# Hybrid layer: gated recurrence, differential attention, cross-attention and output projection

A Trainium2 kernel in Tile, and a series of changes to it. Each change is traced through the code, then its result is given.

The kernel normalises and transposes the rows of `x` and `mem` and splits fp32 operands into F32R high and low parts. It projects them with three TensorE matmuls per product in `mm3`, over 16 column pairs and two passes of two 512-row chunks. ScalarE and VectorE evacuate PSUM, GpSimd takes part of the elementwise work, and queries, keys, values and gates go through DRAM tiles. The attention generator is advanced by `pump` calls inside the second projection pass and inside the first half of `out_proj`, so its `s_steps` and `t_steps` interleave with the projections. Tile derives all semaphores from reads and writes, and the `bufs` count of each tag limits how many tiles can be live.

## The inputs

The reference program's inputs, by name, type and shape:

~~~text
x: float32 [1, 2048, 1024]
mem: float32 [1, 256, 1024]
g_pre: float32 [1024]
g_mem: float32 [1024]
w_in: float32 [1024, 4096]
w_mem_kv: float32 [1024, 1024]
conv_w: float32 [4, 512]
conv_b: float32 [512]
w_rg_a: float32 [8, 64, 64]
b_rg_a: float32 [512]
w_rg_x: float32 [8, 64, 64]
b_rg_x: float32 [512]
lru_lambda: float32 [512]
lambda_q1: float32 [64]
lambda_k1: float32 [64]
lambda_q2: float32 [64]
lambda_k2: float32 [64]
g_subln: float32 [128]
w_out: float32 [1536, 1024]
g_post: float32 [1024]
~~~

## The kernel

This version passes the check below.

~~~python
import math
from contextlib import ExitStack
import concourse.bass as bass
import concourse.tile as tile
from concourse import mybir
from concourse._compat import with_exitstack
from concourse.masks import make_identity
F32 = mybir.dt.float32
F32R = mybir.dt.float32r
AF = mybir.ActivationFunctionType
ALU = mybir.AluOpType
AX = mybir.AxisListType
D = 1024
SEQ = 2048
KB = D // 128
CH = 512
NCH = SEQ // CH
NT = SEQ // 128
NMEM = 256
EPS = 1e-6
LAMBDA_INIT = 0.8 - 0.6 * math.exp(-0.3 * 0.0)
XA_SCALE = 128.0 ** -0.5
DA_SCALE = 0.125
NEG = -1e30
PAIRS = (
    [("qk", h, (8 + h, 12 + h)) for h in (0, 1)]
    + [("v", 0, (16, 17))]
    + [("qk", h, (8 + h, 12 + h)) for h in (2, 3)]
    + [("v", 1, (18, 19)), ("g", 0, (20, 21)), ("g", 1, (22, 23))]
    + [("xa", h, (28 + h, 24 + h)) for h in range(4)]
    + [("rg", b, (b, 4 + b)) for b in range(4)]
)
MEM_PAIRS = [(0, 1), (2, 3), (4, 5), (6, 7)]
V_GPRE, V_GMEM, V_CW, V_CB, V_BA, V_BX, V_LRU, V_SUB, V_N = 0, 8, 16, 32, 36, 40, 44, 48, 49
@with_exitstack
def hybrid_layer(
    ctx: ExitStack,
    tc: tile.TileContext,
    x: bass.AP,
    mem: bass.AP,
    w_in: bass.AP,
    w_mem: bass.AP,
    w_out: bass.AP,
    w_rg: bass.AP,
    vecs: bass.AP,
    lams: bass.AP,
    g_post: bass.AP,
    out: bass.AP,
):
    nc = tc.nc
    PS = bass.MemoryType.PSUM
    const = ctx.enter_context(tc.tile_pool(name="const", bufs=1))
    tiny = ctx.enter_context(tc.tile_pool(name="tiny", bufs=3))
    big = ctx.enter_context(tc.tile_pool(name="big", bufs=6))
    pe = ctx.enter_context(tc.tile_pool(name="pe", bufs=6))
    pw = ctx.enter_context(tc.tile_pool(name="pw", bufs=6))
    p4 = ctx.enter_context(tc.tile_pool(name="p4", bufs=8))
    pt_p = ctx.enter_context(tc.tile_pool(name="pt", bufs=2))
    praw = ctx.enter_context(tc.tile_pool(name="praw", bufs=3))
    p2 = ctx.enter_context(tc.tile_pool(name="p2", bufs=7))
    psM = ctx.enter_context(tc.tile_pool(name="psM", bufs=2, space=PS))
    psS = ctx.enter_context(tc.tile_pool(name="psS", bufs=3, space=PS))
    psO = ctx.enter_context(tc.tile_pool(name="psO", bufs=1, space=PS))
    psT = ctx.enter_context(tc.tile_pool(name="psT", bufs=2, space=PS))
    dr = ctx.enter_context(tc.tile_pool(name="dr", bufs=1, space=bass.MemoryType.DRAM))
    def f4(name, shape=(128, 1024), dt=F32, pool=p4):
        return pool.tile(list(shape), dt, tag="f4", name=name)
    def f2(name, shape=(128, 516), dt=F32):
        return p2.tile(list(shape), dt, tag="f2", name=name)
    def bigt(name, shape, dt=F32R):
        return big.tile(list(shape), dt, tag="big", name=name)
    def ps_m(name, shape=(128, 512)):
        return psM.tile(list(shape), F32, tag="M", name=name)
    def ps_s(name, shape=(128, 512)):
        return psS.tile(list(shape), F32, tag="S", name=name)
    def ps_o(name, shape=(128, 512)):
        return psO.tile(list(shape), F32, tag="O", name=name)
    def ps_t(name, shape=(128, 512)):
        return psT.tile(list(shape), F32, tag="T", name=name)
    def asf(ap):
        return ap.bitcast(F32)
    QD = [[[dr.tile([2, 128, CH], F32, name=f"QD{h}{w}{c}") for c in range(NCH)] for w in range(2)]
          for h in range(4)]
    VD = [[dr.tile([128, 2, 4, 128], F32, name=f"VD{h}{c}") for c in range(NCH)] for h in range(4)]
    GD = [[dr.tile([128, CH], F32, name=f"GD{h}{c}") for c in range(NCH)] for h in range(4)]
    YD = [[dr.tile([4, 128, 4, 128], F32, name=f"YD{g}{c}") for c in range(NCH)] for g in range(3)]
    ident = const.tile([128, 128], F32, name="ident")
    ones_r = const.tile([128, 128], F32R, name="ones_r")
    cmask = const.tile([128, 128], F32, name="cmask")
    vec = const.tile([128, V_N], F32, name="vec")
    lam_in = f2("lam_in", (128, 4, 64))
    lam_s = f2("lam_s", (128, 2, 64))
    sp = const.tile([128, 6, 4], F32, name="sp")
    nlam = const.tile([128, 1], F32, name="nlam")
    epsb = const.tile([128, 1], F32, name="epsb")
    nsp8 = const.tile([128, 4], F32, name="nsp8")
    nsp16 = const.tile([128, 4], F32, name="nsp16")
    gsub = const.tile([128, 1], F32, name="gsub")
    carry = const.tile([128, 4], F32, name="carry")
    halo = const.tile([128, 4, 3], F32, name="halo")
    def setup():
        nc.scalar.dma_start(vec, vecs)
        nc.scalar.dma_start(lam_in, lams.unsqueeze(0).to_broadcast([128, 4, 64]))
        make_identity(nc, ident)
        nc.gpsimd.memset(cmask, 0.0)
        nc.gpsimd.affine_select(
            out=cmask, in_=cmask, pattern=[[-1, 128]], compare_op=ALU.is_ge,
            fill=NEG, base=0, channel_multiplier=1)
        nc.vector.memset(epsb, EPS)
        nc.vector.tensor_scalar(ones_r, ident, 0.0, 1.0, op0=ALU.mult, op1=ALU.add)
    def setup2():
        s = lam_s
        d = sp[:, 0, 0:2]
        lv = lam_in.rearrange("p (a b) d -> p a b d", b=2)
        nc.vector.tensor_mul(s, lv[:, :, 0, :], lv[:, :, 1, :])
        nc.vector.tensor_reduce(out=d, in_=s, op=ALU.add, axis=AX.X)
        nc.scalar.activation(d, d, AF.Exp)
        nc.vector.tensor_sub(nlam, d[:, 1:2], d[:, 0:1])
        nc.vector.tensor_scalar_add(nlam, nlam, -LAMBDA_INIT)
        L = vec[:, V_LRU:V_LRU + 4]
        neg, ab, z, s1, s2, acc = (sp[:, i, :] for i in range(6))
        nc.vector.tensor_scalar_mul(neg, L, -1.0)
        nc.vector.tensor_max(ab, L, neg)
        nc.scalar.activation(z, ab, AF.Exp, scale=-1.0)
        nc.vector.tensor_scalar_add(s1, z, 2.0)
        nc.vector.reciprocal(s1, s1)
        nc.vector.tensor_mul(s1, s1, z)
        nc.vector.tensor_mul(s2, s1, s1)
        nc.vector.memset(acc, 2.0 / 15)
        for n in (13, 11, 9, 7, 5, 3, 1):
            nc.vector.tensor_mul(acc, acc, s2)
            nc.vector.tensor_scalar_add(acc, acc, 2.0 / n)
        nc.vector.tensor_mul(acc, acc, s1)
        nc.vector.tensor_scalar_max(neg, neg, 0.0)
        nc.vector.tensor_add(acc, acc, neg)
        nc.vector.tensor_scalar_mul(nsp8, acc, -8.0)
        nc.vector.tensor_scalar_mul(nsp16, acc, -16.0)
        nc.vector.tensor_scalar_mul(gsub, vec[:, V_SUB:V_SUB + 1], 1.0 - LAMBDA_INIT)
    clock = [0]
    pending = []
    def later(dt, fn):
        pending.append([clock[0] + dt, len(pending), fn])
    def tick():
        clock[0] += 1
        while True:
            due = [p for p in pending if p[0] <= clock[0]]
            if not due:
                return
            for p in due:
                pending.remove(p)
                p[2]()
    def flush():
        while pending:
            tick()
    def split_weight(raw, hi, lo):
        nc.vector.tensor_copy(hi, raw)
        nc.gpsimd.tensor_sub(lo, raw, asf(hi))
    def load_piece(src):
        raw = praw.tile([128, 512], F32, tag="raw", name="wraw")
        nc.sync.dma_start(raw, src)
        return raw
    def conv_piece(raw):
        w = f4("wp", (128, 2, 2, 256), F32R, pw)
        split_weight(raw, w[:, 0].rearrange("p a b -> p (a b)"), w[:, 1].rearrange("p a b -> p (a b)"))
        return w
    def mm3(o, wh, wl, xh, xl, first, last):
        nc.tensor.matmul(o, wh, xh, start=first, stop=False)
        nc.tensor.matmul(o, wl, xh, start=False, stop=False)
        nc.tensor.matmul(o, wh, xl, start=False, stop=last)
    def norm_rows(tiles):
        n = len(tiles)
        parts = len(tiles[0])
        ss = tiny.tile([128, n * parts], F32, tag="ss", name="ss")
        for i, ps in enumerate(tiles):
            for j, p in enumerate(ps):
                junk = f4("junk", pool=p4)
                nc.scalar.activation(junk[:, :p.shape[1]], p, AF.Square,
                                     accum_out=ss[:, i * parts + j:i * parts + j + 1])
        yield
        r = tiny.tile([128, n], F32, tag="rst", name="rst")
        if parts > 1:
            nc.vector.tensor_reduce(out=r, in_=ss.rearrange("p (a b) -> p a b", b=parts), op=ALU.add, axis=AX.X)
        else:
            nc.vector.tensor_copy(r, ss)
        nc.scalar.activation(r, r, AF.Sqrt, scale=1.0 / D, bias=epsb)
        nc.vector.reciprocal(r, r)
        for i, ps in enumerate(tiles):
            for p in ps:
                nc.vector.tensor_scalar_mul(p, p, r[:, i:i + 1])
        yield
    def transpose_norm(tiles, dst, gcol):
        n = len(tiles)
        half = tiles[0][0].shape[1]
        for kb in range(KB):
            t = ps_t("xt", (128, n, 128))
            j, off = divmod(kb * 128, half)
            for i in range(n):
                nc.tensor.transpose(t[:, i, :], tiles[i][j][:, off:off + 128], ident)
            tf = t.rearrange("p a b -> p (a b)")
            g = vec[:, gcol + kb:gcol + kb + 1]
            nc.scalar.activation(dst[0][:, kb, :], tf, AF.Copy, scale=g)
            nc.vector.scalar_tensor_tensor(dst[1][:, kb, :], tf, g, asf(dst[0][:, kb, :]),
                                           op0=ALU.mult, op1=ALU.subtract)
            yield
    def run(gen, n=None):
        k = 0
        for _ in gen:
            k += 1
            if n is not None and k >= n:
                return True
        return False
    def load_rows(src, n, name):
        ts = []
        for i in range(n):
            t = f4(name, pool=pe)
            nc.sync.dma_start(t, src[i * 128:(i + 1) * 128, :])
            ts.append([t])
        return ts
    def new_hnT(c):
        hnT[c] = [bigt(f"hnT{c}{l}", (128, KB, CH)) for l in range(2)]
    def prep_x(c, rows):
        yield from norm_rows(rows)
        yield from transpose_norm(rows, hnT[c], V_GPRE)
    hnT = {}
    setup()
    mrows = load_rows(mem, 2, "memx")
    mraw = [load_piece(w_mem[i]) for i in range(4)]
    new_hnT(0)
    xr0 = load_rows(x, 4, "xrow")
    mT = bigt("memT", (128, 2, KB, NMEM))
    memT = [mT[:, 0], mT[:, 1]]
    setup2()
    run(norm_rows(mrows))
    run(transpose_norm(mrows, memT, V_GMEM))
    kmh = f4("kmh", (128, 4, NMEM), F32R)
    kml = f4("kml", (128, 4, NMEM), F32R)
    vmh = f4("vmh", (128, 2, 512), F32R)
    vml = f4("vml", (128, 2, 512), F32R)
    gen0 = prep_x(0, xr0)
    wpc = [conv_piece(r) for r in mraw]
    nraw = []
    xr1 = None
    for p in range(4):
        for half in range(2):
            if p < 3:
                nraw.append(load_piece(w_mem[4 * (p + 1) + 2 * half]))
                nraw.append(load_piece(w_mem[4 * (p + 1) + 2 * half + 1]))
            else:
                nraw.append(load_piece(w_in[2 * half]))
                nraw.append(load_piece(w_in[2 * half + 1]))
            o = ps_m("kv", (128, 256))
            for kb in range(KB):
                w = wpc[kb // 2]
                if p < 2:
                    cs = slice(half * 128, half * 128 + 128)
                    mm3(o, w[:, 0, kb % 2, cs], w[:, 1, kb % 2, cs],
                        memT[0][:, kb, :], memT[1][:, kb, :], kb == 0, kb == KB - 1)
                else:
                    tk = slice(half * 128, half * 128 + 128)
                    mm3(o, memT[0][:, kb, tk], memT[1][:, kb, tk], w[:, 0, kb % 2, :], w[:, 1, kb % 2, :],
                        kb == 0, kb == KB - 1)
            if p < 2:
                hi, lo = kmh[:, 2 * p + half, :], kml[:, 2 * p + half, :]
            else:
                cs = slice((p - 2) * 256, (p - 2) * 256 + 256)
                hi, lo = vmh[:, half, cs], vml[:, half, cs]
            nc.scalar.copy(hi, o)
            nc.vector.tensor_sub(lo, o, asf(hi))
            if p == 1 and half == 0:
                xr1 = load_rows(x[512:1024, :], 4, "xrow")
            run(gen0, 2)
        wpc = [conv_piece(r) for r in nraw]
        nraw = []
    run(gen0)
    state = {}
    def ev_qk(h, c, which, o):
        t = f4("qkhl", (128, 2, CH), F32R)
        if which == 0:
            nc.scalar.activation(t[:, 0], o, AF.Copy, scale=DA_SCALE)
            nc.vector.scalar_tensor_tensor(t[:, 1], o, DA_SCALE, asf(t[:, 0]), op0=ALU.mult, op1=ALU.subtract)
        else:
            nc.scalar.copy(t[:, 0], o)
            nc.vector.tensor_sub(t[:, 1], o, asf(t[:, 0]))
        nc.sync.dma_start(QD[h][which][c].rearrange("l p t -> p l t"), asf(t))
    def ev_v(hp, c, half, o):
        t = f4("vhl", (128, 2, 2, 2, 128), F32R)
        ov = o.rearrange("p (t h d) -> p h t d", t=2, h=2)
        for hh in range(2):
            nc.scalar.copy(t[:, 0, hh], ov[:, hh])
            nc.vector.tensor_sub(t[:, 1, hh], ov[:, hh], asf(t[:, 0, hh]))
        for hh in range(2):
            nc.sync.dma_start(VD[2 * hp + hh][c][:, :, 2 * half:2 * half + 2, :], asf(t[:, :, hh]))
    def ev_g(hp, c, half, o):
        t = f2("gs", (128, CH))
        nc.scalar.activation(t, o, AF.Silu)
        nc.sync.dma_start(GD[2 * hp + half][c], t)
    def store_y(g, k, c, y):
        nc.sync.dma_start(YD[g][c][:, :, k, :].rearrange("t p k -> p t k"),
                          y.rearrange("p (t k) -> p t k", k=128))
    def ev_xa(h, c, which, o):
        if which == 0:
            sg = f2("xag", (128, CH))
            nc.scalar.activation(sg, o, AF.Silu)
            state["xag"] = sg
            return
        sg = state.pop("xag")
        q = f4("xaq", (128, 2, CH), F32R)
        nc.scalar.copy(q[:, 0], o)
        nc.vector.tensor_sub(q[:, 1], o, asf(q[:, 0]))
        later(1, lambda: xa_s(h, c, q, sg))
    def xa_s(h, c, q, sg):
        P = f4("xap", (128, 4, 256))
        nm = tiny.tile([128, 4], F32, tag="xam", name="xam")
        l = tiny.tile([128, 4], F32, tag="xal", name="xal")
        for j in range(2):
            s = ps_s("xas", (128, 2, 256))
            for b in range(2):
                i = 2 * j + b
                ts = slice(i * 128, i * 128 + 128)
                mm3(s[:, b, :], q[:, 0, ts], q[:, 1, ts], kmh[:, h, :], kml[:, h, :], True, True)
            js = slice(2 * j, 2 * j + 2)
            nc.vector.tensor_reduce(out=nm[:, js], in_=s, op=ALU.max, axis=AX.X)
            nc.vector.tensor_scalar_mul(nm[:, js], nm[:, js], -XA_SCALE)
            for b in range(2):
                i = 2 * j + b
                nc.scalar.activation(P[:, i, :], s[:, b, :], AF.Exp, scale=XA_SCALE,
                                     bias=nm[:, i:i + 1], accum_out=l[:, i:i + 1])
        nc.vector.reciprocal(l, l)
        for i in range(4):
            nc.gpsimd.tensor_scalar(P[:, i, :], P[:, i, :], l[:, i:i + 1], 1.0, op0=ALU.mult, op1=ALU.mult)
        later(1, lambda: xa_t(h, c, P, sg))
    def xa_t(h, c, P, sg):
        pt = []
        for m in range(2):
            t = ps_t("xat")
            for i in range(4):
                nc.tensor.transpose(t[:, i * 128:(i + 1) * 128], P[:, i, m * 128:(m + 1) * 128], ident)
            hl = f4("xapt", (128, 2, CH), F32R)
            hi, lo = hl[:, 0, :], hl[:, 1, :]
            nc.scalar.copy(hi, t)
            nc.vector.tensor_sub(lo, t, asf(hi))
            pt.append((hi, lo))
        later(1, lambda: xa_v(h, c, pt, sg))
    def xa_v(h, c, pt, sg):
        o = ps_s("xao")
        es = slice(h * 128, h * 128 + 128)
        for m in range(2):
            mm3(o, vmh[:, m, es], vml[:, m, es], pt[m][0], pt[m][1], m == 0, m == 1)
        nc.vector.tensor_mul(sg, o, sg)
        store_y(2, h, c, sg)
    def rg_weights():
        raw = f4("rgraw", (128, 1024))
        nc.sync.dma_start(raw, w_rg)
        state["rgh"] = f4("rgh", (128, 4, 2, 128), F32R)
        state["rgl"] = f4("rgl", (128, 4, 2, 128), F32R)
        split_weight(raw, state["rgh"].rearrange("p a b c -> p (a b c)"),
                     state["rgl"].rearrange("p a b c -> p (a b c)"))
    def ev_rg(b, c, which, o):
        if which == 0:
            xr = f2("xr")
            if c == 0:
                nc.gpsimd.memset(xr[:, 0:3], 0.0)
            else:
                nc.gpsimd.tensor_copy(xr[:, 0:3], halo[:, b, :])
            nc.scalar.copy(xr[:, 3:515], o)
            if c < NCH - 1:
                nc.gpsimd.tensor_copy(halo[:, b, :], xr[:, 512:515])
            xc = f2("xc")
            cw = V_CW + 4 * b
            nc.vector.tensor_scalar(xc[:, 0:CH], xr[:, 0:CH], vec[:, cw:cw + 1], vec[:, V_CB + b:V_CB + b + 1],
                                    op0=ALU.mult, op1=ALU.add)
            for k in range(1, 4):
                nc.vector.scalar_tensor_tensor(xc[:, 0:CH], xr[:, k:k + CH], vec[:, cw + k:cw + k + 1],
                                               xc[:, 0:CH], op0=ALU.mult, op1=ALU.add)
            xh = f4("xchl", (128, 2, CH), F32R)
            nc.vector.tensor_copy(xh[:, 0], xc[:, 0:CH])
            nc.gpsimd.tensor_sub(xh[:, 1], xc[:, 0:CH], asf(xh[:, 0]))
            state["xc"] = xc, xh
            return
        xc, xh = state.pop("xc")
        gs = f2("rgg", (128, CH))
        nc.scalar.activation(gs, o, AF.Sigmoid)
        nc.vector.tensor_mul(gs, o, gs)
        later(1, lambda: rg_gates(b, c, xc, xh, gs))
    def rg_gates(b, c, xc, xh, gs):
        ri = f4("ri", (128, 2, CH))
        for g in range(2):
            o = ps_s("rgo")
            mm3(o, state["rgh"][:, b, g, :], state["rgl"][:, b, g, :], xh[:, 0], xh[:, 1], True, True)
            bc = (V_BA, V_BX)[g] + b
            nc.scalar.activation(ri[:, g, :], o, AF.Sigmoid, bias=vec[:, bc:bc + 1])
        r, i = ri[:, 0, :], ri[:, 1, :]
        a = f2("rga", (128, CH))
        nc.scalar.activation(a, r, AF.Exp, scale=nsp8[:, b:b + 1])
        nc.scalar.activation(r, r, AF.Exp, scale=nsp16[:, b:b + 1])
        nc.gpsimd.tensor_mul(i, i, xc[:, 0:CH])
        nc.vector.tensor_scalar(r, r, 1.0, 1.0, op0=ALU.min, op1=ALU.subtract)
        nc.scalar.activation(r, r, AF.Sqrt, scale=-1.0)
        nc.gpsimd.tensor_mul(i, i, r)
        nc.vector.tensor_tensor_scan(r, a, i, 0.0 if c == 0 else carry[:, b:b + 1], op0=ALU.mult, op1=ALU.add)
        if c < NCH - 1:
            nc.gpsimd.tensor_copy(carry[:, b:b + 1], r[:, CH - 1:CH])
        nc.vector.tensor_mul(gs, r, gs)
        store_y(0, b, c, gs)
    def load_kv(h, n, small):
        ks, vs = [], []
        for i in range(n):
            if small:
                ks.append(f4("k2", (128, 2, CH), F32R, pw if i < 3 else p4))
                vs.append(f4("v2", (128, 2, 4, 128), F32R, pw if i < 3 else p4))
            else:
                if i % 2 == 0:
                    t = bigt("kv", (128, 4, 1024))
                ks.append(t[:, i % 2, :].rearrange("p (c t) -> p c t", c=2))
                vs.append(t[:, 2 + i % 2, :].rearrange("p (l t e) -> p l t e", l=2, t=4))
        for i in range(n):
            for l in range(2):
                nc.sync.dma_start(asf(ks[i][l * 64:(l + 1) * 64]),
                                  QD[h][1][i][l].rearrange("(c r) t -> r c t", c=2))
            nc.sync.dma_start(asf(vs[i]), VD[h][i])
        return ks, vs
    def load_q2(h, qb):
        t = f2("q2", (128, 2, 2, 128), F32R)
        cs = slice((qb % 4) * 128, (qb % 4) * 128 + 128)
        for ab in range(2):
            for l in range(2):
                rows = slice(64 * (l ^ ab), 64 * (l ^ ab) + 64)
                nc.sync.dma_start(asf(t[rows, ab]),
                                  QD[h][0][qb // 4][l, :, cs].rearrange("(c r) t -> r c t", c=2))
        return t
    def s_steps(h, pr, ks, res):
        for b in range(2):
            qb = 2 * pr + b
            q2 = load_q2(h, qb)
            kend = (qb + 1) * 128
            nk = (kend + 511) // 512
            nm = tiny.tile([128, 2, nk], F32, tag="nm", name="nm")
            l = tiny.tile([128, 2, nk], F32, tag="l", name="l")
            e = {}
            for kc in range(nk):
                w = min(512, kend - 512 * kc)
                for c in range(2):
                    s = ps_s("s")
                    for ab in range(2):
                        nc.tensor.matmul(s[:, 0:w], q2[:, ab, c, :], ks[kc][:, c, 0:w], start=ab == 0, stop=ab == 1)
                    if kc == nk - 1:
                        nc.vector.tensor_add(s[:, w - 128:w], s[:, w - 128:w], cmask)
                    nc.vector.tensor_reduce(out=nm[:, c, kc:kc + 1], in_=s[:, 0:w], op=ALU.max, axis=AX.X, negate=True)
                    if kc % 2 == 0:
                        e[kc // 2, c] = f4("e", pool=pe)
                    k0 = (kc % 2) * 512
                    nc.scalar.activation(e[kc // 2, c][:, k0:k0 + w], s[:, 0:w], AF.Exp, bias=nm[:, c, kc:kc + 1],
                                         accum_out=l[:, c, kc:kc + 1])
                    yield
            f = tiny.tile([128, 2, nk], F32, tag="f", name="f")
            if nk == 1:
                nc.vector.reciprocal(f, l)
                nc.vector.tensor_mul(f[:, 1, :], f[:, 1, :], nlam)
            else:
                m = tiny.tile([128, 2, 1], F32, tag="m", name="m")
                r = tiny.tile([128, 2, 1], F32, tag="r", name="r")
                nc.vector.tensor_reduce(out=m, in_=nm, op=ALU.min, axis=AX.X)
                nc.vector.tensor_sub(f, m.to_broadcast([128, 2, nk]), nm)
                nc.scalar.activation(f, f, AF.Exp)
                nc.vector.tensor_mul(l, l, f)
                nc.vector.tensor_reduce(out=r, in_=l, op=ALU.add, axis=AX.X)
                nc.vector.reciprocal(r, r)
                nc.vector.tensor_mul(r[:, 1, :], r[:, 1, :], nlam)
                nc.vector.tensor_mul(f, f, r.to_broadcast([128, 2, nk]))
            for kc in range(nk):
                w = min(512, kend - 512 * kc)
                k0 = (kc % 2) * 512
                e1, e2 = (e[kc // 2, c][:, k0:k0 + w] for c in range(2))
                nc.gpsimd.tensor_scalar(e2, e2, f[:, 1, kc:kc + 1], 1.0, op0=ALU.mult, op1=ALU.mult)
                nc.vector.scalar_tensor_tensor(e1, e1, f[:, 0, kc:kc + 1], e2, op0=ALU.mult, op1=ALU.add)
            res[b] = [e[u, 0] for u in range((nk + 1) // 2)]
    def t_steps(h, pr, vs, P):
        o = ps_o("o", (128, 256))
        prev = None
        def pv(kp, hi, lo):
            for k in range(2):
                kb = 2 * kp + k
                last = kb == 2 * pr + 1
                cs = slice(k * 256, k * 256 + (128 if last else 256))
                ot = o[:, 128:256] if last else o
                v = vs[kb // 4]
                mm3(ot, v[:, 0, kb % 4, :], v[:, 1, kb % 4, :], hi[:, cs], lo[:, cs], kb == 0, last)
        for kp in range(pr + 1):
            t = ps_t("pt")
            hl = pt_p.tile([128, 2, 512], F32R, tag="pt", name="pthl")
            hi, lo = hl[:, 0, :], hl[:, 1, :]
            n = 0
            for k in range(2):
                kb = 2 * kp + k
                ks = slice((kb % 8) * 128, (kb % 8) * 128 + 128)
                for b in range(2):
                    if kb <= 2 * pr + b:
                        nc.tensor.transpose(t[:, n:n + 128], P[b][kb // 8][:, ks], ident)
                        n += 128
            nc.scalar.copy(hi[:, 0:n], t[:, 0:n])
            nc.vector.tensor_sub(lo[:, 0:n], t[:, 0:n], asf(hi[:, 0:n]))
            if prev is not None:
                pv(*prev)
            prev = kp, hi, lo
            yield
        pv(*prev)
        A = f2("oa", (128, 2, 256))
        gt = f2("gt", (128, 256))
        c, j = divmod(pr, 2)
        nc.sync.dma_start(gt, GD[h][c][:, j * 256:j * 256 + 256])
        nc.scalar.copy(A[:, 0, :], o)
        nc.gpsimd.tensor_mul(A[:, 1, :], A[:, 0, :], A[:, 0, :])
        B = f2("sq", (128, 2, 256), F32R)
        nc.scalar.copy(B[:, 0, :], A[:, 1, :])
        nc.gpsimd.tensor_sub(B[:, 1, :], A[:, 1, :], asf(B[:, 0, :]))
        nc.gpsimd.tensor_mul(A[:, 0, :], A[:, 0, :], gt)
        yield
        s = ps_t("ss", (128, 256))
        nc.tensor.matmul(s, ones_r, B[:, 0, :], start=True, stop=False)
        nc.tensor.matmul(s, ones_r, B[:, 1, :], start=False, stop=True)
        r = A[:, 1, :]
        nc.scalar.activation(r, s, AF.Ln, scale=1.0 / 128, bias=epsb)
        nc.scalar.activation(r, r, AF.Exp, scale=-0.5)
        nc.vector.scalar_tensor_tensor(r, A[:, 0, :], gsub, r, op0=ALU.mult, op1=ALU.mult)
        nc.sync.dma_start(YD[1][c][2 * j:2 * j + 2, :, h, :].rearrange("t p k -> p t k"),
                          r.rearrange("p (t k) -> p t k", k=128))
        yield
    kvt = {}
    def get_kv(h, part):
        if (h, part) not in kvt:
            kvt.clear()
            kvt[h, part] = load_kv(h, 2 if part == 0 else 4, part == 1 and h >= 2)
        return kvt[h, part]
    def attention(jobs):
        def n_s(pr):
            return sum(2 * ((2 * pr + b) // 4 + 1) for b in range(2))
        def start(h, pr):
            ks, vs = get_kv(h, pr // 4)
            res = {}
            return s_steps(h, pr, ks, res), t_steps(h, pr, vs, res)
        T = None
        for i, (h, pr) in enumerate(jobs):
            if T is None:
                S, T = start(h, pr)
                for _ in S:
                    yield
            nt = pr + 3
            nj = jobs[i + 1] if i + 1 < len(jobs) else None
            if nj is None or (nj[0] != h and nj[1] == 4 and nj[0] != 2):
                S, T2, ns = iter(()), None, 0
            else:
                S, T2 = start(*nj)
                ns = n_s(nj[1])
            k = 0
            for j, _ in enumerate(T):
                yield
                while k < (j + 1) * ns // nt:
                    run(S, 1)
                    k += 1
                    yield
            run(S)
            T = T2
    def count_steps(jobs):
        return sum(sum(2 * ((2 * pr + b) // 4 + 1) for b in range(2)) + pr + 3 for _, pr in jobs)
    def paced(gen, n_steps, n_calls):
        st = [0, 0]
        def call():
            st[0] += 1
            want = st[0] * n_steps // n_calls
            run(gen, want - st[1]) if want > st[1] else None
            st[1] = max(want, st[1])
        return call
    def project(chunks, pieces, next_w, pump, hooks):
        npair = len(PAIRS)
        for p, (kind, idx, cols) in enumerate(PAIRS):
            if kind == "rg" and "rgh" not in state:
                rg_weights()
            raws, nxt = [], []
            def src(i):
                if p + 1 < npair:
                    return w_in[4 * (p + 1) + i]
                return None if next_w is None else next_w[i]
            more = src(0) is not None
            for u in range(4):
                c, half = chunks[u // 2], u % 2
                hook = hooks.get((p, u))
                if hook is not None:
                    hook()
                o = ps_m("ip")
                hh, hl = hnT[c]
                steps = []
                for kb in range(KB):
                    w = pieces[kb // 2]
                    if kind == "v":
                        for t in range(2):
                            tk = slice((2 * half + t) * 128, (2 * half + t + 1) * 128)
                            ot = o[:, t * 256:(t + 1) * 256]
                            steps.append((t, kb, ot, hh[:, kb, tk], hl[:, kb, tk], w[:, 0, kb % 2, :],
                                          w[:, 1, kb % 2, :]))
                    else:
                        cs = slice(half * 128, half * 128 + 128)
                        steps.append((0, kb, o, w[:, 0, kb % 2, cs], w[:, 1, kb % 2, cs], hh[:, kb, :], hl[:, kb, :]))
                steps.sort(key=lambda s: s[:2])
                for i, (_, kb, ot, wh, wl, xh, xl) in enumerate(steps):
                    mm3(ot, wh, wl, xh, xl, kb == 0, kb == KB - 1)
                    if (i + 1) % (len(steps) // 2) == 0:
                        pump()
                {"qk": ev_qk, "v": ev_v, "g": ev_g, "xa": ev_xa, "rg": ev_rg}[kind](idx, c, half, o)
                if more:
                    if u < 2:
                        raws += [load_piece(src(2 * u)), load_piece(src(2 * u + 1))]
                    if u in (1, 2):
                        nxt.append(conv_piece(raws[u - 1]))
                tick()
            if more:
                nxt += [conv_piece(raws[2]), conv_piece(raws[3])]
            pieces = nxt
        return pieces
    gens = []
    def pump_prep():
        if gens:
            if not run(gens[0], 2):
                gens.pop(0)
    def start_prep(c, rows):
        def go():
            new_hnT(c)
            gens.append(prep_x(c, rows() if callable(rows) else rows))
        return go
    xr3 = []
    hooksA = {
        (0, 0): start_prep(1, xr1),
        (2, 0): start_prep(2, lambda: load_rows(x[1024:1536, :], 4, "xrow")),
        (5, 0): lambda: xr3.extend(load_rows(x[1536:2048, :], 4, "xrow")),
    }
    pieces = project((0, 1), wpc, [w_in[i] for i in range(4)], pump_prep, hooksA)
    new_hnT(3)
    gens.append(prep_x(3, xr3))
    jobsB = [(h, pr) for h in range(4) for pr in range(4)] + [(h, pr) for h in (0, 1) for pr in range(4, 8)]
    jobsC = [(h, pr) for h in (2, 3) for pr in range(4, 8)]
    att = attention(jobsB + jobsC)
    pumpB = paced(att, count_steps(jobsB), 128)
    run(gens.pop())
    project((2, 3), pieces, None, pumpB, {})
    flush()
    wout = {}
    def load_wout(grp):
        t = [bigt("wout", (128, 4, D)) for _ in range(2)]
        for kb in range(4):
            for j in range(2):
                cs = slice(j * 512, (j + 1) * 512)
                split_weight(load_piece(w_out[4 * grp + kb, :, cs]), t[0][:, kb, cs], t[1][:, kb, cs])
        wout[grp] = t
    load_wout(0)
    load_wout(2)
    load_wout(1)
    gp = f4("gp")
    nc.sync.dma_start(gp, g_post.unsqueeze(0).to_broadcast([128, D]))
    def y_granule(tt, grp):
        raw = praw.tile([128, 512], F32, tag="raw", name="yraw")
        nc.sync.dma_start(raw, YD[grp][tt // 4][tt % 4])
        g = f4("yg", (128, 2, 4, 128), F32R)
        hi, lo = g[:, 0].rearrange("p a b -> p (a b)"), g[:, 1].rearrange("p a b -> p (a b)")
        nc.scalar.copy(hi, raw)
        nc.gpsimd.tensor_sub(lo, raw, asf(hi))
        return g
    grans = {}
    def out_proj(tts):
        for tt in tts:
            res = f4("res")
            ss = tiny.tile([128, 2], F32, tag="oss", name="oss")
            gs = {g: grans.pop((tt, g)) if (tt, g) in grans else y_granule(tt, g) for g in (0, 2, 1)}
            for half in range(2):
                cs = slice(half * 512, half * 512 + 512)
                o = ps_m("po")
                for gi, grp in enumerate((0, 2, 1)):
                    g, wt = gs[grp], wout[grp]
                    for kb in range(4):
                        mm3(o, g[:, 0, kb, :], g[:, 1, kb, :], wt[0][:, kb, cs], wt[1][:, kb, cs],
                            gi == 0 and kb == 0, gi == 2 and kb == 3)
                        if kb % 2 == 1:
                            yield
                    if half == 1 and tt + 1 in tts:
                        grans[tt + 1, grp] = y_granule(tt + 1, grp)
                nc.vector.tensor_copy(res[:, cs], o)
                junk = f2("junk", (128, 512))
                nc.scalar.activation(junk, o, AF.Square, accum_out=ss[:, half:half + 1])
            r = tiny.tile([128, 1], F32, tag="r3", name="r3")
            xt = f4("xres")
            nc.sync.dma_start(xt, x[tt * 128:(tt + 1) * 128, :])
            nc.vector.tensor_add(r, ss[:, 0:1], ss[:, 1:2])
            nc.scalar.activation(r, r, AF.Sqrt, scale=1.0 / D, bias=epsb)
            nc.vector.reciprocal(r, r)
            nc.vector.scalar_tensor_tensor(res, res, r, gp, op0=ALU.mult, op1=ALU.mult)
            nc.gpsimd.tensor_add(xt, xt, res)
            nc.sync.dma_start(out[tt * 128:(tt + 1) * 128, :], xt)
    pumpC = paced(att, count_steps(jobsC), 8 * 12)
    for _ in out_proj(range(0, 8)):
        pumpC()
    run(att)
    for _ in out_proj(range(8, 16)):
        pass
def kernel(**inputs):
    import numpy as _np
    import concourse.bacc as _bacc
    import concourse.tile as _tile
    from concourse import mybir as _mybir
    from concourse.bass_utils import run_bass_kernel_spmd as _run
    a = {k: _np.asarray(v) for k, v in inputs.items()}
    def pieces(w, pairs):
        w = w.reshape(4, 2, 128, -1, 128)
        return _np.stack([
            w[:, :, :, list(p), :].transpose(0, 2, 1, 3, 4).reshape(4, 128, 512) for p in pairs
        ]).reshape(-1, 128, 512)
    def cols(v, n):
        return v.reshape(n, 128).T
    w_rg = _np.zeros((128, 4, 2, 128), _np.float32)
    for g, w in enumerate((a["w_rg_a"], a["w_rg_x"])):
        for b in range(4):
            for hh in range(2):
                s = slice(64 * hh, 64 * hh + 64)
                w_rg[s, b, g, s] = w[2 * b + hh]
    vecs = _np.concatenate([
        cols(a["g_pre"], 8), cols(a["g_mem"], 8),
        a["conv_w"].reshape(4, 4, 128).transpose(2, 1, 0).reshape(128, 16),
        cols(a["conv_b"], 4), cols(a["b_rg_a"], 4), cols(a["b_rg_x"], 4),
        cols(a["lru_lambda"], 4), cols(a["g_subln"], 1)], axis=1)
    lams = _np.stack([a["lambda_q1"], a["lambda_k1"], a["lambda_q2"], a["lambda_k2"]])
    feeds = [
        ("x", a["x"].reshape(SEQ, D)),
        ("mem", a["mem"].reshape(NMEM, D)),
        ("w_in", pieces(a["w_in"], [p[2] for p in PAIRS])),
        ("w_mem", pieces(a["w_mem_kv"], MEM_PAIRS)),
        ("w_out", a["w_out"].reshape(12, 128, D)),
        ("w_rg", w_rg.reshape(128, 1024)),
        ("vecs", vecs),
        ("lams", lams),
        ("g_post", a["g_post"]),
    ]
    nc = _bacc.Bacc("TRN2", target_bir_lowering=False, num_devices=1)
    arrays, args = {}, []
    for name, v in feeds:
        v = _np.ascontiguousarray(v)
        arrays[f"in_{name}_dram"] = v
        args.append(nc.dram_tensor(f"in_{name}_dram", v.shape, _mybir.dt.from_np(v.dtype),
                                   kind="ExternalInput").ap())
    args.append(nc.dram_tensor("out_0_dram", (SEQ, D), _mybir.dt.from_np(_np.dtype("float32")),
                               kind="ExternalOutput").ap())
    with _tile.TileContext(nc) as tc:
        hybrid_layer(tc, *args)
    r = _run(nc, [arrays], core_ids=[0])
    return r.results[0]["out_0_dram"].reshape(1, SEQ, D)
~~~

## The check

Each version is built for the chip and then run in the instruction-level simulator with its race detector on. The run must end, and the outputs must be finite and agree with the reference within bounds. A version can fail by a data race (a PSUM bank conflict among them), a semaphore race, a deadlock, NaN or inf, wrong values, a read of memory that it has not written, or a refusal by the build. The simulator fills memory that was never written with NaN and refuses most reads of bytes that still belong to an earlier tile. Tile gives a tile its slot at its first write; tiles of one tag take their slots in the order in which the code first writes them, while other ready work may be reordered; a deadlock over slots is found when the kernel is built.

## Change 1, to the kernel above

~~~diff
--- before.py
+++ after.py
@@ -487,8 +487,7 @@
                 mm3(ot, v[:, 0, kb % 4, :], v[:, 1, kb % 4, :], hi[:, cs], lo[:, cs], kb == 0, last)
         for kp in range(pr + 1):
             t = ps_t("pt")
-            hl = pt_p.tile([128, 2, 512], F32R, tag="pt", name="pthl")
-            hi, lo = hl[:, 0, :], hl[:, 1, :]
+            hi, lo = f2("pth", (128, 512), F32R), f2("ptl", (128, 512), F32R)
             n = 0
             for k in range(2):
                 kb = 2 * kp + k
~~~

In `t_steps`, the `hl` tile from `pt_p` is replaced by two separate `f2` tiles, `pth` and `ptl`, drawn from `p2`. Two things are to be checked: whether the seven `f2` slots cover `pth` and `ptl` beside the `q2`, `xag`, `xc`, `oa`, `gt` and `sq` tiles live at the same time, and whether the `hi` and `lo` kept in `prev` stay intact until `pv` reads them.

An `f2` slot is sized for 516 fp32 columns, so a 512-wide `pth` or `ptl` fits. In code order a T step that has just written its new pair still holds the pair in `prev`: four tiles. The paused `s_steps` holds one `q2`. `xa_v` runs two ticks after `xa_s`, so at a pump the projection side holds at most two `xag`, or one `xag` and one `xc`. The sum is 4 + 1 + 2 = 7. After the last `pv(*prev)`, `oa`, `gt` and `sq` give 3 + 1 + 2 = 6. Between pumps, attention holds at most three tiles and the projection side, in `ev_rg` or `rg_gates`, at most three. The count never passes seven, so the oldest unwritten tile always finds a slot.

`prev` keeps the two tile objects, and the next iteration allocates other ones. Their slots return only after the matmuls of `pv` have read them. `scalar.copy` and `tensor_sub` write n columns, 512 or, at kp = pr, 384; `pv` reads 0:256 and then 256:512 or 256:384, all of them written.

Verdict: it passes the check.

Result: the version passed the check.

## Change 2, on top of change 1

~~~diff
--- before.py
+++ after.py
@@ -52,19 +52,15 @@
     const = ctx.enter_context(tc.tile_pool(name="const", bufs=1))
     tiny = ctx.enter_context(tc.tile_pool(name="tiny", bufs=3))
     big = ctx.enter_context(tc.tile_pool(name="big", bufs=6))
-    pe = ctx.enter_context(tc.tile_pool(name="pe", bufs=6))
-    pw = ctx.enter_context(tc.tile_pool(name="pw", bufs=6))
-    p4 = ctx.enter_context(tc.tile_pool(name="p4", bufs=8))
-    pt_p = ctx.enter_context(tc.tile_pool(name="pt", bufs=2))
-    praw = ctx.enter_context(tc.tile_pool(name="praw", bufs=3))
-    p2 = ctx.enter_context(tc.tile_pool(name="p2", bufs=7))
+    p4 = ctx.enter_context(tc.tile_pool(name="p4", bufs=20))
+    p2 = ctx.enter_context(tc.tile_pool(name="p2", bufs=12))
     psM = ctx.enter_context(tc.tile_pool(name="psM", bufs=2, space=PS))
     psS = ctx.enter_context(tc.tile_pool(name="psS", bufs=3, space=PS))
     psO = ctx.enter_context(tc.tile_pool(name="psO", bufs=1, space=PS))
     psT = ctx.enter_context(tc.tile_pool(name="psT", bufs=2, space=PS))
     dr = ctx.enter_context(tc.tile_pool(name="dr", bufs=1, space=bass.MemoryType.DRAM))
-    def f4(name, shape=(128, 1024), dt=F32, pool=p4):
-        return pool.tile(list(shape), dt, tag="f4", name=name)
+    def f4(name, shape=(128, 1024), dt=F32):
+        return p4.tile(list(shape), dt, tag="f4", name=name)
     def f2(name, shape=(128, 516), dt=F32):
         return p2.tile(list(shape), dt, tag="f2", name=name)
     def bigt(name, shape, dt=F32R):
@@ -156,11 +152,11 @@
         nc.vector.tensor_copy(hi, raw)
         nc.gpsimd.tensor_sub(lo, raw, asf(hi))
     def load_piece(src):
-        raw = praw.tile([128, 512], F32, tag="raw", name="wraw")
+        raw = f2("wraw", (128, 512))
         nc.sync.dma_start(raw, src)
         return raw
     def conv_piece(raw):
-        w = f4("wp", (128, 2, 2, 256), F32R, pw)
+        w = f4("wp", (128, 2, 2, 256), F32R)
         split_weight(raw, w[:, 0].rearrange("p a b -> p (a b)"), w[:, 1].rearrange("p a b -> p (a b)"))
         return w
     def mm3(o, wh, wl, xh, xl, first, last):
@@ -173,7 +169,7 @@
         ss = tiny.tile([128, n * parts], F32, tag="ss", name="ss")
         for i, ps in enumerate(tiles):
             for j, p in enumerate(ps):
-                junk = f4("junk", pool=p4)
+                junk = f4("junk")
                 nc.scalar.activation(junk[:, :p.shape[1]], p, AF.Square,
                                      accum_out=ss[:, i * parts + j:i * parts + j + 1])
         yield
@@ -212,7 +208,7 @@
     def load_rows(src, n, name):
         ts = []
         for i in range(n):
-            t = f4(name, pool=pe)
+            t = f4(name)
             nc.sync.dma_start(t, src[i * 128:(i + 1) * 128, :])
             ts.append([t])
         return ts
@@ -335,8 +331,7 @@
             t = ps_t("xat")
             for i in range(4):
                 nc.tensor.transpose(t[:, i * 128:(i + 1) * 128], P[:, i, m * 128:(m + 1) * 128], ident)
-            hl = f4("xapt", (128, 2, CH), F32R)
-            hi, lo = hl[:, 0, :], hl[:, 1, :]
+            hi, lo = f2("xah", (128, CH), F32R), f2("xalo", (128, CH), F32R)
             nc.scalar.copy(hi, t)
             nc.vector.tensor_sub(lo, t, asf(hi))
             pt.append((hi, lo))
@@ -406,8 +401,8 @@
         ks, vs = [], []
         for i in range(n):
             if small:
-                ks.append(f4("k2", (128, 2, CH), F32R, pw if i < 3 else p4))
-                vs.append(f4("v2", (128, 2, 4, 128), F32R, pw if i < 3 else p4))
+                ks.append(f4("k2", (128, 2, CH), F32R))
+                vs.append(f4("v2", (128, 2, 4, 128), F32R))
             else:
                 if i % 2 == 0:
                     t = bigt("kv", (128, 4, 1024))
@@ -447,7 +442,7 @@
                         nc.vector.tensor_add(s[:, w - 128:w], s[:, w - 128:w], cmask)
                     nc.vector.tensor_reduce(out=nm[:, c, kc:kc + 1], in_=s[:, 0:w], op=ALU.max, axis=AX.X, negate=True)
                     if kc % 2 == 0:
-                        e[kc // 2, c] = f4("e", pool=pe)
+                        e[kc // 2, c] = f4("e")
                     k0 = (kc % 2) * 512
                     nc.scalar.activation(e[kc // 2, c][:, k0:k0 + w], s[:, 0:w], AF.Exp, bias=nm[:, c, kc:kc + 1],
                                          accum_out=l[:, c, kc:kc + 1])
@@ -537,19 +532,16 @@
             ks, vs = get_kv(h, pr // 4)
             res = {}
             return s_steps(h, pr, ks, res), t_steps(h, pr, vs, res)
-        T = None
+        S, T = start(*jobs[0])
+        for _ in S:
+            yield
         for i, (h, pr) in enumerate(jobs):
-            if T is None:
-                S, T = start(h, pr)
-                for _ in S:
-                    yield
             nt = pr + 3
-            nj = jobs[i + 1] if i + 1 < len(jobs) else None
-            if nj is None or (nj[0] != h and nj[1] == 4 and nj[0] != 2):
+            if i + 1 < len(jobs):
+                S, T2 = start(*jobs[i + 1])
+                ns = n_s(jobs[i + 1][1])
+            else:
                 S, T2, ns = iter(()), None, 0
-            else:
-                S, T2 = start(*nj)
-                ns = n_s(nj[1])
             k = 0
             for j, _ in enumerate(T):
                 yield
@@ -655,7 +647,7 @@
     gp = f4("gp")
     nc.sync.dma_start(gp, g_post.unsqueeze(0).to_broadcast([128, D]))
     def y_granule(tt, grp):
-        raw = praw.tile([128, 512], F32, tag="raw", name="yraw")
+        raw = f2("yraw", (128, 512))
         nc.sync.dma_start(raw, YD[grp][tt // 4][tt % 4])
         g = f4("yg", (128, 2, 4, 128), F32R)
         hi, lo = g[:, 0].rearrange("p a b -> p (a b)"), g[:, 1].rearrange("p a b -> p (a b)")
~~~

The pools `pe`, `pw`, `pt_p` and `praw` are folded into a larger `p4` and `p2`, and `attention` now always starts the next job during the current one. Two things are to be checked: whether the twenty `f4` slots cover `k2`, `v2`, `e`, `wp` and `yg` tiles in write order, and whether `load_kv` can get `big` slots while the previous job's `vs` are still read.

When job (1, 4) starts beside T of (0, 7), in `xa` head 3 at u = 1, `f4` holds `kmh`, `kml`, `vmh`, `vml`, the `rgh` and `rgl` kept from the first pass, four `wp` and four `e`: fourteen of twenty. Slots remain, but `e` and `wp` now share one tag, so every later `wp` must be written after the first `e` of (1, 4).

`hnT[2]` and `hnT[3]` hold four `big` slots and head 0's two `kv` the rest. `load_kv` for head 1 therefore waits until `pv` of (0, 7) has read `vs`. Without `ks` the first `s` of (1, 4) is not written. Its `e` and the later `wp` wait, and so does `xao` of `xa_v`, which follows that `s` in tag `S`.

`p2` then keeps four `wraw` (for `wp`), two `xah`, two `xalo` and two `xag` (for `xa_v`), and one `q2` (for `ks`): eleven. The kp = 0 pair has been returned. At kp = 1, `pth` is the twelfth and `ptl` finds no slot. Without `lo`, `pv` cannot read `vs`, head 0's `kv` stay held, `ks` never loads, and none of the eleven is released.

Verdict: it deadlocks.

Result: the version deadlocked.

~~~text
DeadlockException: Deadlock detected!
Tile kv_8952 (needed by I-8954, InstDMACopy from kernel.py::413) is waiting for a slot of tag 'big' of pool 'big' (bufs=6); all of that tag's slots are held by hnT20_1033, hnT21_1034, hnT30_3906, hnT31_3907, kv_7162, kv_7163.
Tile ip_9142 (needed by I-9143, InstMatmult from kernel.py::163) is waiting for a slot of tag 'M' of pool 'psM' (bufs=2); all of that tag's slots are held by ip_8883, ip_9038.
Tile pt_9104 (needed by I-9107, InstMatmult from kernel.py::492) is waiting for a slot of tag 'T' of pool 'psT' (bufs=2); all of that tag's slots are held by pt_9051, pt_9084.
[cut]
~~~

## Change 3, to the kernel above

~~~diff
--- before.py
+++ after.py
@@ -538,19 +538,16 @@
             ks, vs = get_kv(h, pr // 4)
             res = {}
             return s_steps(h, pr, ks, res), t_steps(h, pr, vs, res)
-        T = None
+        S, T = start(*jobs[0])
+        for _ in S:
+            yield
         for i, (h, pr) in enumerate(jobs):
-            if T is None:
-                S, T = start(h, pr)
-                for _ in S:
-                    yield
             nt = pr + 3
-            nj = jobs[i + 1] if i + 1 < len(jobs) else None
-            if nj is None or (nj[0] != h and nj[1] == 4 and nj[0] != 2):
+            if i + 1 < len(jobs):
+                S, T2 = start(*jobs[i + 1])
+                ns = n_s(jobs[i + 1][1])
+            else:
                 S, T2, ns = iter(()), None, 0
-            else:
-                S, T2 = start(*nj)
-                ns = n_s(nj[1])
             k = 0
             for j, _ in enumerate(T):
                 yield
@@ -656,7 +653,7 @@
     gp = f4("gp")
     nc.sync.dma_start(gp, g_post.unsqueeze(0).to_broadcast([128, D]))
     def y_granule(tt, grp):
-        raw = praw.tile([128, 512], F32, tag="raw", name="yraw")
+        raw = f2("yraw", (128, 512))
         nc.sync.dma_start(raw, YD[grp][tt // 4][tt % 4])
         g = f4("yg", (128, 2, 4, 128), F32R)
         hi, lo = g[:, 0].rearrange("p a b -> p (a b)"), g[:, 1].rearrange("p a b -> p (a b)")
~~~

`attention` now starts each next job alongside the current `T` without exception, and `y_granule` takes its raw tile from `f2` instead of `praw`. Two things are to be checked: whether `load_kv` at every head change can get its `big`, `pw` and `p4` slots while the previous job's `vs` are still read, and whether seven `f2` slots cover `yraw` beside `q2`, `oa`, `gt`, `sq` and `junk`.

The dropped test kept (3, 3) from (0, 4), (0, 7) from (1, 4) and (2, 7) from (3, 4). `hnT[2]` and `hnT[3]` hold four `big` slots; head 3's one `kv` leaves one free, head 0's two leave none. The old T needs `pt`, `pthl`, `o` and a `P` already written, nothing from `big`, `pw` or `p4`. Only `psT` is shared, with `xat`, and (3, 3) ends its `pt` before any `xat` of that pass. `paced` puts kp 0–3 of (0, 7) before the `xat` of head 3, chunk 2. Their `pv` frees the first `kv`, which gives `ks[0]`, the first `s`, then `xas` and that `xat`. kp 4–7 precede the next `xat` and free the second. At (3, 4), head 2's `k2` are finished, its `v2` go with kp 0–7, and `psT` serves only `pt` and `ss`.

`yraw` is written and last read inside `y_granule`: one live tile. Beside it paused attention holds `q2`, `oa` and `sq`, four of seven. Inside a T step `q2`, `oa`, `gt` and `sq` are four, and `junk` lasts one instruction.

Verdict: it passes the check.

Result: the version passed the check.

## Change 4, on top of change 3

~~~diff
--- before.py
+++ after.py
@@ -653,7 +653,7 @@
     gp = f4("gp")
     nc.sync.dma_start(gp, g_post.unsqueeze(0).to_broadcast([128, D]))
     def y_granule(tt, grp):
-        raw = f2("yraw", (128, 512))
+        raw = praw.tile([128, 512], F32, tag="raw", name="yraw")
         nc.sync.dma_start(raw, YD[grp][tt // 4][tt % 4])
         g = f4("yg", (128, 2, 4, 128), F32R)
         hi, lo = g[:, 0].rearrange("p a b -> p (a b)"), g[:, 1].rearrange("p a b -> p (a b)")
~~~

The raw tile in `y_granule` is taken from `praw` under tag `raw` again, instead of from `f2`, while the always-overlapped `attention` stays. Two things are to be checked: whether the three `raw` slots come free in write order as `wraw` tiles of `load_wout` and `yraw` tiles share them, and whether `attention` jobs emitted by `pumpC` can release the `big` slots that `load_wout(1)` needs.

`load_wout` writes eight `wraw` per group, 24 in all, and the `yraw` tiles follow them in tag `raw`. Each `wraw` is read by one VectorE copy and one GpSimd subtract, each `yraw` by `scalar.copy` and a GpSimd subtract. The first 16 go into `wout` tiles that take the four slots left by `hnT[2]` and `hnT[3]`. Those of group 1 can hold all three `raw` slots until their `big` tiles exist, and the `yraw` tiles wait behind them. So this place rests on the release of `big`.

`pumpB` ends at step 348 with T of (1, 7) past kp 4, so head 1's first `kv` (`vs[0]`, `vs[1]`) needs no further step, and the second needs kp 5–7 from `pumpC`. These stand after `load_wout(1)` in the code, but everything is traced before scheduling and ready work may go ahead. They take `pt` from `psT`, `pthl` from `pt_p`, the existing `o` and a `P` already written: nothing from `raw`, `big` or `p4`. The last `pv` frees the second slot, group 1 is split, and the three `raw` slots return to `yraw` in order.

Verdict: it passes the check.

Result: the version passed the check.
